# A change to a kernel

A Trainium2 kernel in Tile. Each change is traced through the code before it is run; then its result is given, and at the end why.

## The inputs

From the reference program:

~~~python
D_MODEL = 1024
BATCH = 1
SEQ = 512
DEPTH = 2
N_EVEN = (DEPTH + 1) // 2
N_ODD = DEPTH // 2
D_A = D_MODEL // 2
D_B = D_MODEL // 2
CONV_A = 31
CONV_B = 3
D_IN_EVEN = 2 * D_A + 3 * D_B
D_RNN = D_MODEL
RNN_BLOCK = 256
RNN_HEADS = D_RNN // RNN_BLOCK
CONV_C = 4
LRU_C = 8.0
N_EXPERTS = 16
N_EXPERT_GROUPS = 4
EXPERTS_PER_GROUP = N_EXPERTS // N_EXPERT_GROUPS
TOP_K = 2
D_EXPERT = D_MODEL
MOE_BLOCK = 128
LN_EPS = 1e-5
ALPHA = (2.0 * DEPTH) ** 0.25
BETA = (8.0 * DEPTH) ** -0.25
kernel_name = "hybrid_conformer_shortconv_rglru_grouped_moe_deepnorm"
_drawn_inputs = setup_inputs
def setup_inputs(seed: int = 0) -> dict:
    key = jax.random.key(seed)
    ks = jax.random.split(key, 26)
    nrm = lambda k, shape, s: jax.random.normal(k, shape, jnp.float32) * s
    a0 = jax.random.uniform(ks[19], (N_ODD, D_RNN), jnp.float32, 0.9, 0.999)
    s0 = a0 ** (1.0 / LRU_C)
    lam = jnp.log(s0) - jnp.log1p(-s0)
    return {
        "x": nrm(ks[0], (BATCH, SEQ, D_MODEL), 1.0),
        "ln1_g": 1.0 + nrm(ks[1], (DEPTH, D_MODEL), 0.02),
        "ln1_b": nrm(ks[2], (DEPTH, D_MODEL), 0.02),
        "ln2_g": 1.0 + nrm(ks[3], (DEPTH, D_MODEL), 0.02),
        "ln2_b": nrm(ks[4], (DEPTH, D_MODEL), 0.02),
        "even_w_in": nrm(ks[5], (N_EVEN, D_MODEL, D_IN_EVEN), D_MODEL ** -0.5),
        "even_a_dw": nrm(ks[6], (N_EVEN, CONV_A, D_A), CONV_A ** -0.5),
        "even_a_dw_b": nrm(ks[7], (N_EVEN, D_A), 0.02),
        "even_a_ln_g": 1.0 + nrm(ks[8], (N_EVEN, D_A), 0.02),
        "even_a_ln_b": nrm(ks[9], (N_EVEN, D_A), 0.02),
        "even_b_dw": nrm(ks[10], (N_EVEN, CONV_B, D_B), CONV_B ** -0.5),
        "even_w_out": nrm(ks[11], (N_EVEN, D_A + D_B, D_MODEL), BETA * (D_A + D_B) ** -0.5),
        "odd_w_in": nrm(ks[12], (N_ODD, D_MODEL, 2 * D_RNN), D_MODEL ** -0.5),
        "odd_c_dw": nrm(ks[13], (N_ODD, CONV_C, D_RNN), CONV_C ** -0.5),
        "odd_c_dw_b": nrm(ks[14], (N_ODD, D_RNN), 0.02),
        "odd_w_gate_a": nrm(ks[15], (N_ODD, RNN_HEADS, RNN_BLOCK, RNN_BLOCK), RNN_BLOCK ** -0.5),
        "odd_b_gate_a": nrm(ks[16], (N_ODD, RNN_HEADS, RNN_BLOCK), 0.02),
        "odd_w_gate_x": nrm(ks[17], (N_ODD, RNN_HEADS, RNN_BLOCK, RNN_BLOCK), RNN_BLOCK ** -0.5),
        "odd_b_gate_x": nrm(ks[18], (N_ODD, RNN_HEADS, RNN_BLOCK), 0.02),
        "odd_lam": lam,
        "odd_w_out": nrm(ks[20], (N_ODD, D_RNN, D_MODEL), BETA * D_RNN ** -0.5),
        "w_router": nrm(ks[21], (D_MODEL, N_EXPERTS), D_MODEL ** -0.5),
        "b_router": nrm(ks[22], (N_EXPERTS,), 0.01),
        "moe_w1": nrm(ks[23], (DEPTH, N_EXPERTS, D_MODEL, D_EXPERT), D_MODEL ** -0.5),
        "moe_w3": nrm(ks[24], (DEPTH, N_EXPERTS, D_MODEL, D_EXPERT), D_MODEL ** -0.5),
        "moe_w2": nrm(ks[25], (DEPTH, N_EXPERTS, D_EXPERT, D_MODEL), BETA * D_EXPERT ** -0.5),
    }
def setup_inputs(seed=0):
    import zlib
    import numpy as np
    out = dict(_drawn_inputs(seed))
    spreads = {}
    factors = {'even_a_ln_g': 3.03, 'even_a_ln_b': 4.335, 'odd_b_gate_a': 32.962, 'odd_b_gate_x': 8.0}
    for name, (base, spread) in spreads.items():
        noise = np.random.default_rng([zlib.crc32(name.encode()), seed]).standard_normal(out[name].shape)
        drawn = base * np.exp(spread * noise) if base else spread * noise
        out[name] = __import__('jax').numpy.asarray(drawn.astype(out[name].dtype))
    for name, factor in factors.items():
        out[name] = (out[name] * factor).astype(out[name].dtype)
    return out
~~~

## The kernel

This version passes the check below. Parts that the changes do not touch are left out, as marked.

~~~python
import math
from collections import deque
from contextlib import ExitStack
import concourse.bass as bass
import concourse.tile as tile
from concourse import mybir
from concourse.bass import ds
from concourse.masks import make_identity
from concourse._compat import with_exitstack
F32 = mybir.dt.float32
F32R = mybir.dt.float32r
BF = mybir.dt.bfloat16
I32 = mybir.dt.int32
AF = mybir.ActivationFunctionType
OP = mybir.AluOpType
AX = mybir.AxisListType
P = 128
T = 512
NT = T // P
D = 1024
KD = D // P
HALF = 512
E = 16
NG = 4
EPG = E // NG
# ... lines 26 to 122 stand in the diff
        self.dbg = dbg or {}
        self.cp = ctx.enter_context(tc.tile_pool(name="consts", bufs=1))
        self.vp = ctx.enter_context(tc.tile_pool(name="vp", bufs=NV))
        self.rp = ctx.enter_context(tc.tile_pool(name="rows", bufs=1))
        self.wp = ctx.enter_context(tc.tile_pool(name="wp", bufs=NW))
        self.sp = ctx.enter_context(tc.tile_pool(name="small", bufs=3))
# ... lines 129 to 134 stand in the diff
        return f"{s}{self.n}"
    def take(self, pool, shape, dt, s, tag):
        if self.kept is None:
            return pool.tile(list(shape), dt, name=self.nm(s), tag=tag)
        key = (tag, s, tuple(shape))
# ... lines 140 to 153 stand in the diff
    def S(self, shape, dt=F32, s="s", bufs=3):
        return self.sp.tile(shape, dt, name=self.nm(s), tag=s, bufs=bufs)
    def hilo(self, hi, lo, src, act=True):
        if act:
            self.nc.scalar.activation(hi, src, AF.Copy)
        else:
            self.nc.vector.tensor_copy(hi, src)
        self.nc.vector.tensor_tensor(lo, src, hi.bitcast(F32), op=OP.subtract)
    def identity(self):
        eye = self.W([P, P], F32, "eye")
# ... lines 164 to 166 left out
        self.ident = self.identr.bitcast(F32)
        t = self.C([P, 1])
        self.nc.scalar.activation(t, eye[:, 0:1], AF.Sigmoid)
    def consts(self):
# ... lines 171 to 174 left out
        nc.gpsimd.affine_select(out=self.tri, in_=self.ones, pattern=[[1, P]], compare_op=OP.is_gt,
                                fill=0.0, base=0, channel_multiplier=-1)
# ... lines 177 to 199 left out
    def router_weights(self, g, b):
# ... lines 201 to 219 left out
        ps = self.bank([P, 2, E])
        nc.tensor.matmul(ps, one, s, start=True, stop=True)
        v.tensor_copy(self.lb, ps)
        yield
    def param_rows(self, rows, width, q):
        src = self.V([P, 1024], F32, "prow")
        self.nc.vector.memset(src[:, 0:width], 0.0)
        o = 0
        for r in rows:
            q.dma_start(src[o:o + r.shape[0], 0:width], r)
            o += r.shape[0]
        return src, width, o
# ... lines 232 to 238 stand in the diff
    def bcast_rows(self, vec, s, q=None):
        t = self.R("in" if s[0] == "g" else "out", s)
        (q or self.nc.scalar).dma_start(t, bass.AP(tensor=vec.tensor, offset=vec.offset, ap=[[0, P], [1, D]]))
        return t
    def stats(self, parts):
        st = self.S([P, 2, 6], F32, "bst", bufs=4)
        for h, q in enumerate(parts):
            self.nc.vector.bn_stats(st[:, h], q)
        return self.moments(st[:, 0:len(parts)])
    def moments(self, st):
        nc = self.nc
        mv = self.S([P, 5], F32, "mv", bufs=4)
        nc.vector.bn_aggr(mv[:, 0:2], st)
# ... lines 252 to 254 left out
    def halves(self, z, n=HALF):
        return [z[:, h * n:(h + 1) * n] for h in range(2)]
# ... lines 257 to 263 stand in the diff
                                             x[:, (2 * b + j) * P:(2 * b + j + 1) * P], self.ident)
            res.append(ps)
        return res
    def scaled(self, ps, b, gb, on_act):
        nc = self.nc
        v = self.W([P, 2, 2 * P], F32, "xv")
# ... lines 270 to 276 left out
    def split_half(self, xT, src, b, half):
        c = slice(half * 2 * P, (half + 1) * 2 * P)
        if b not in xT:
            xT[b] = [self.V([P, 2, T], F32R, "xT") for _ in range(2)]
        hi, lo = xT[b]
# ... lines 282 to 292 left out
    def project_in(self, xT, w):
        wh, wl = w
        ps = self.bank()
# ... lines 296 to 301 left out
        ws = []
        halves[0](lambda: ws.append(get()))
        ps = [self.bank(), self.bank()]
# ... lines 305 to 315 left out
        for _ in range(min(n, len(self.wo_left))):
            self.wo[self.wo_left.pop(0)] = self.ws.get()
    def out_part(self, t, ks, mix, first, last, hs=(0, 1)):
# ... lines 319 to 325 left out
        steps = [(i, k, h) for i, k in enumerate(ks) for h in hs]
        if last and t == NT - 1:
            steps.sort(key=lambda s: s[2])
        for i, k, h in steps:
            mh, ml = mix(k, t)
            wh, wl = self.wo[k]
# ... lines 332 to 335 left out
    def out_all(self, seq, ks, mix, g, b, ops):
        ws = self.ws
        B, A = ks[:4], ks[4:]
        for w in seq.split():
# ... lines 340 to 342 left out
            elif o in "GH":
                self.out_part(n, B, mix, True, False, [int(o == "H")])
            elif o == "A":
                self.out_part(n, A, mix, False, True)
            elif o == "X":
                self.out_part(3, A[:n], mix, False, False)
            elif o == "Y":
                self.out_part(3, A[n:], mix, False, True)
            elif o == "f":
# ... lines 352 to 354 left out
            elif o == "r":
                self.router_tile(n, g, b)
            elif o == "w":
# ... lines 358 to 365 stand in the diff
            elif o == "L":
                ws.lead = n
                ws.later = []
# ... lines 369 to 371 left out
    def rows_begin(self, src):
        self.xsrc, self.xrows, self.z = src, {}, {}
        for t in range(2):
            self.rows_load(t)
    def rows_load(self, t):
        self.xrows[t] = []
        for h in range(2):
            x = self.W([P, HALF], F32, "xr")
            self.nc.scalar.dma_start(x, self.xsrc[t * P:(t + 1) * P, h * HALF:(h + 1) * HALF])
            self.xrows[t].append(x)
    def out_sum(self, t, h):
# ... lines 383 to 385 left out
        z, st = self.z[t]
# ... lines 387 to 393 left out
    def out_done(self, t):
        z, st = self.z[t]
        self.z[t] = z, self.moments(st)
        del self.xrows[t], self.po[t]
    def plan_even(self):
# ... lines 399 to 404 left out
        for idx, c in enumerate(self.order0):
            self.ws.plan_cols(self.I["even_w_in"][0], c)
            if 15 <= idx < 19:
                self.ws.plan_rows(self.I["even_w_out"][0], ks.pop(0))
        for k in ks:
            self.ws.plan_rows(self.I["even_w_out"][0], k)
    def korder(self, layer):
        return list(range(KD)) if layer else [4, 5, 6, 7, 0, 1, 2, 3]
    def conv_mixer(self, xT, first, prm, hook):
        nc, ws = self.nc, self.ws
        W_A, B_A, W_B = 0, 31, 34
        self.out_begin(self.korder(0))
# ... lines 417 to 423 stand in the diff
            for s in list(range(2, 31)) + [1]:
                if s == 1:
                    o = self.conv[i] = self.W([P, T], F32, "cacc")
                    nc.vector.tensor_copy(o[:, 0:1], acc[:, 0:1])
                nc.vector.scalar_tensor_tensor(o[:, s:], av[:, 0:T - s], prm[:, i, 30 - s:31 - s],
                                               acc[:, s:], op0=OP.mult, op1=OP.add)
                yield
        def conv_g(i, av):
            acc = self.W([P, T], F32, "cacc")
            nc.scalar.activation(acc, av, AF.Identity, bias=prm[:, i, B_A:B_A + 1],
                                 scale=prm[:, i, W_A + 30:W_A + 31])
            self.conv[i] = acc
            for s in range(1, 31):
                tmp = self.W([P, T], F32, "ctmp")
                nc.scalar.activation(tmp[:, 0:T - s], av[:, 0:T - s], AF.Copy, scale=prm[:, i, 30 - s:31 - s])
# ... lines 439 to 497 left out
    def even_out(self, prm, g, b, meanwhile):
# ... lines 499 to 501 left out
        def norm(t):
            ps = self.bank()
            for i in range(4):
                nc.tensor.transpose(ps[:, i * P:(i + 1) * P], self.conv[i][:, t * P:(t + 1) * P], self.ident)
            mv = self.stats([ps])
            nt[t] = self.W([P, HALF], F32, "nt")
            nc.vector.tensor_scalar(nt[t], ps, mv[:, 0:1], mv[:, 3:4], op0=OP.subtract, op1=OP.mult)
        def back(t):
            ps = self.bank([P, 4, P])
            for i in range(4):
                nc.tensor.transpose(ps[:, i], nt[t][:, i * P:(i + 1) * P], self.ident)
            sl = self.W([P, 4, P], F32, "sl")
            for i in range(4):
                nc.scalar.activation(sl[:, i], ps[:, i], AF.Silu,
                                     bias=prm[:, i, BE_A:BE_A + 1], scale=prm[:, i, G_A:G_A + 1])
            am[t] = self.V([P, 2, 4, P], F32R, "mixa")
            self.hilo(am[t][:, 0], am[t][:, 1], sl)
        def mix(k, t):
# ... lines 520 to 526 stand in the diff
        self.order1 = ("x0 a0 x1 i0 x2 g0 x3 y0 x4 g1 a1 x5 y1 i1 x6 g2 y2 x7 y3 g3 o y4 o y5 o y6 o y7").split()
        w_in = I["odd_w_in"][0]
        ks = self.korder(1)
        for s in self.order1:
            n = int(s[1:] or 0)
            if s[0] == "x":
                ws.plan_cols(w_in, KD + n)
            elif s[0] == "y":
                ws.plan_cols(w_in, n)
            elif s[0] in "ai":
                w = I["odd_w_gate_a" if s[0] == "a" else "odd_w_gate_x"][0]
                ws.plan(4, w[2 * n:2 * n + 2].rearrange("h (k p) n -> p (h k) n", p=P))
            elif s[0] == "o":
                ws.plan_rows(I["odd_w_out"][0], ks.pop(0))
# ... lines 541 to 562 left out
    def rglru_mixer(self, xT, first, wa, prm, hook):
        nc, ws, v, lsc = self.nc, self.ws, self.nc.vector, self.lsc
        W_C, B_C, B_GA, B_GX = 0, 4, 5, 6
        hs, self.mixo = {}, {}
        xc, xch = {}, {}
        wg = {0: [wa]}
        ys, work = {}, deque()
# ... lines 570 to 604 left out
        def gates(h):
            tp, t1 = [], []
            for i in range(2):
                j = 2 * h + i
                got = []
                for w, bias in ((wg[h // 2][0], B_GA), (wg[h // 2][1], B_GX)):
                    wh, wl = w
                    c0, k0 = i * P, 2 * (h % 2)
# ... lines 613 to 628 left out
        for pos, item in enumerate(self.order1):
# ... lines 630 to 644 left out
            elif kind == "y":
                ps = self.project_in(xT, ws.get())
                y = self.W([P, T], F32, "gy")
                nc.scalar.activation(y, ps, AF.Gelu_apprx_tanh)
                ys[n] = y
                spend(4.0)
            elif kind in "ai":
                if item != "a0":
                    wg.setdefault(n, []).append(ws.get())
            elif kind == "g":
                gates(n)
                if n % 2:
                    wg.pop(n // 2)
                spend(3.0)
            else:
                self.out_weights(1)
# ... lines 661 to 667 stand in the diff
            self.router_turn(t, h)
        self.out_done(t)
        for h in range(2):
            self.router_logits(t, h)
        store = self.router_tile(t, g, b, True)
# ... lines 673 to 690 stand in the diff
        self.rows = []
        for layer in range(2):
            pair = [self.tc.dram_tile([T + P, D], F32, name=self.nm(s)) for s in ("x1d", "acc")]
            for d in pair:
                self.nc.scalar.dma_start(d[T:T + P], src)
            self.rows.append(pair)
    def router_turn(self, t, h):
        nc = self.nc
        if h == 0:
            self.zT = self.V([P, KD, P], F32, "zT")
        z, ps = self.z[t][0], self.bank()
        for i in range(4):
            k = 4 * h + i
            nc.tensor.transpose(ps[:, i * P:(i + 1) * P], z[:, k * P:(k + 1) * P], self.ident)
        nc.scalar.activation(self.zT[:, 4 * h:4 * h + 4].rearrange("p k n -> p (k n)"), ps, AF.Copy)
# ... lines 706 to 708 left out
    def router_tile(self, t, g, b, last=False):
# ... lines 710 to 721 left out
        parts = list(zip(self.halves(x1), self.halves(g), self.halves(b)))
# ... lines 723 to 738 left out
    def route(self, meanwhile):
# ... lines 740 to 748 left out
        lg = self.logit.rearrange("p t (g e) -> p (t g) e", g=NG)
# ... lines 750 to 781 left out
        v.tensor_reduce(gm[:, :, 1:2], tg(ge), axis=AX.X, op=OP.max)
        v.tensor_tensor(tg(ge), tg(ge), gm[:, :, 1:2].broadcast_to([P, NT, NG]), op=OP.is_equal)
# ... lines 784 to 790 stand in the diff
        for t in range(NT):
            nc.tensor.matmul(ps[:, 1, 0], self.ones, ab[:, t], start=(t == 0), stop=(t == NT - 1))
        self.pos = self.S([P, NT, E], F32, "pos", bufs=1)
        v.scalar_tensor_tensor(self.pos, ps[:, 0], 1.0, ab, op0=OP.add, op1=OP.mult)
# ... lines 795 to 826 left out
    def slots(self, cols, between=None):
        return self.slot_rows(cols, [self.one_hot(pos) for pos, _ in cols], between)
    def one_hot(self, pos, eng=None):
        S = self.W([P, NT, P], BF, "S")
        for t in range(NT):
            (eng or self.nc.vector).tensor_scalar(S[:, t], self.iota, pos[:, t:t + 1], None, op0=OP.is_equal)
        return S
# ... lines 834 to 840 stand in the diff
        res = [(ii[:, i:i + 1], sg[:, i:i + 1]) for i in range(n)]
        mid = 6 if between is None else 3
        for i, ((_, aux), S) in enumerate(zip(cols, hot)):
# ... lines 844 to 846 left out
        v.tensor_tensor(u[:, 0:n], u[:, 0:n], ps[:, :, 0], op=OP.add)
# ... lines 848 to 854 stand in the diff
        return res
    def gather(self, slot):
        xe = self.R("in", "xe")
        self.nc.gpsimd.indirect_dma_start(
# ... lines 859 to 926 stand in the diff
        for h in range(2):
            nc.scalar.activation(y[:, h * HALF:(h + 1) * HALF], ys[h], AF.Identity, scale=slot[1])
        nc.gpsimd.indirect_dma_start(
# ... lines 930 to 995 stand in the diff
                    nc.vector.memset(it, 0.0)
                    self.kept = {}
# ... lines 998 to 1005 stand in the diff
        nc.gpsimd.iota(it, pattern=[[1, T]], base=0, channel_multiplier=0, allow_small_or_imprecise_dtypes=True)
        self.place = self.W([P, T], F32R, "place")
        tf = self.S([P, 1], F32, "tok", bufs=1)
        nc.vector.tensor_copy(tf, tok)
        nc.vector.tensor_scalar(self.place, it, tf, None, op0=OP.is_equal)
    def base_begin(self):
        nc = self.nc
        self.bz, self.bs, self.bp, self.yhl, self.bst = [], {}, {}, {}, {}
        for t in range(NT):
            z = self.V([P, D], F32, "az")
            self.nc.gpsimd.dma_start(z, self.acc[t * P:(t + 1) * P])
            self.bz.append(z)
    def base_split(self, t):
        z = self.bz[t]
        h, l = self.V([P, D], F32R, "azh"), self.V([P, D], F32R, "azl")
        self.nc.scalar.activation(h, z, AF.Copy)
        self.nc.gpsimd.tensor_tensor(l, z, h.bitcast(F32), op=OP.subtract)
        self.bs[t] = (h, l)
        self.bz[t] = None
    def base_mm(self, t, h):
        ps = self.bp[t, h] = self.bank()
        for i, q in enumerate(self.bs[t]):
            self.nc.tensor.matmul(ps, self.identr, q[:, h * HALF:(h + 1) * HALF], start=(i == 0), stop=False)
    def share(self, h, ps, gate):
        hi, lo = self.W([P, HALF], F32R, "yh"), self.W([P, HALF], F32R, "yl")
        self.nc.scalar.activation(hi, ps, AF.Copy, scale=gate)
        self.nc.vector.scalar_tensor_tensor(lo, ps, gate, hi.bitcast(F32), op0=OP.mult, op1=OP.subtract)
        self.yhl[h] = (hi, lo)
    def total_half(self, t, h):
        ps = self.bp[t, h]
        for i, q in enumerate(self.yhl[h]):
            self.nc.tensor.matmul(ps, self.place[:, t * P:(t + 1) * P], q, start=False, stop=(i == 1))
        if h == 0:
            self.bst[t] = self.S([P, 2, 6], F32, "bst", bufs=4)
        self.nc.vector.bn_stats(self.bst[t][:, h], ps)
# ... lines 1041 to 1043 left out
    def extra(self, layer, it):
        nc, v, I = self.nc, self.nc.vector, self.I
# ... lines 1046 to 1056 left out
        er = nc.gpsimd.value_load(ei[0:1, 0:1], min_val=0, max_val=E - 1)
        v.tensor_scalar(g[:, 3:4], g[:, 0:1], -1.0, float(E), op0=OP.mult, op1=OP.add)
        v.tensor_scalar(f[:, 1], self.desc, g[:, 3:4], None, op0=OP.is_equal)
        t = self.W([P, NT, E], F32, "xp")
        v.tensor_tensor(t, self.pos, f[:, 1:2].broadcast_to([P, NT, E]), op=OP.mult)
        pos = self.S([P, NT], F32, "xpos", bufs=1)
        v.tensor_reduce(pos, t, axis=AX.X, op=OP.add)
        v.tensor_scalar(pos, pos, g[:, 2:3], None, op0=OP.add)
        ax = self.W([P, NT, 6, E], F32, "xax")
# ... lines 1066 to 1068 left out
        v.tensor_reduce(af, ax, axis=AX.X, op=OP.add)
        a6 = self.S([P, NT, 6], BF, "xa6", bufs=1)
# ... lines 1071 to 1082 stand in the diff
            self.nc.vector.tensor_copy(t[:, i], self.aux[:, i].rearrange("p e c -> p c e"))
        return t.rearrange("p t c e -> p (t c) e")
@with_exitstack
def build(ctx, tc, I, out, dbg=None, stop=None):
    k = Trunk(ctx, tc, I, out, dbg)
    nc = tc.nc
    ctx.enter_context(tc.manual_schedule())
    ws = k.ws
    k.identity()
    xt = []
    def load(ts):
        for t in ts:
            x = k.V([P, D], F32, "x")
            nc.sync.dma_start(x, I["x"][0][t * P:(t + 1) * P])
            xt.append(x)
# ... lines 1098 to 1106 stand in the diff
    load((2, 3))
    ws.pump(4)
    rows0 = k.param_rows([I["even_a_dw"][0], I["even_a_dw_b"], I["even_a_ln_g"], I["even_a_ln_b"],
                          I["even_b_dw"][0]], 512, nc.gpsimd)
    rows1 = k.param_rows([I["odd_c_dw"][0], I["odd_c_dw_b"], I["odd_b_gate_a"].rearrange("o h n -> o (h n)"),
                          I["odd_b_gate_x"].rearrange("o h n -> o (h n)"), I["odd_lam"],
                          I["ln2_g"][0:1], I["ln2_b"][0:1], I["ln1_g"], I["ln1_b"]], 1024, nc.gpsimd)
    xT = {}
    def half(h, weights=None):
        for b, ps in enumerate(k.turn_half(xt[2 * h:2 * h + 2])):
# ... lines 1117 to 1121 left out
    ws.cap = 4
    first, xT = k.project_first(xT, ws.get, (lambda w: half(0, w), lambda: half(1)))
    ws.lead = 2
    ws.ahead()
    prm, prm1 = k.C([P, 4, 37]), k.C([P, KD, 14])
    steps = []
    def hook(idx):
        if idx == 1:
            k.channel_params(*rows0, prm)
        if idx == 2:
            ws.low(nc.gpsimd)
            ws.cap = 18
        if idx == 3:
            k.consts()
            k.dram_rows(rows1[0])
        if idx == 5:
            k.channel_params(*rows1, prm1)
            steps.append(k.router_weights(prm1[:, :, 10:11], prm1[:, :, 12:13]))
            next(steps[0])
        if idx in (8, 10):
            next(steps[0])
            ws.lead = 3
        if idx == 12:
# ... lines 1145 to 1151 stand in the diff
    xT = None
# ... lines 1153 to 1159 stand in the diff
    g1 = b1 = None
    k.moe(0, lambda: None)
    x2d = tc.dram_tile([T, D], F32, name="x2d")
    xT, ns, mvs = {}, [], []
    gb = prm1[:, :, 8:10]
    def normalise(t):
        pss, mv = mvs[t]
        nc.vector.scalar_tensor_tensor(mv[:, 4:5], mv[:, 0:1], -1.0, mv[:, 3:4], op0=OP.mult, op1=OP.mult)
        n = k.V([P, D], F32, "n2")
        for q, ps in zip(k.halves(n), pss):
            nc.scalar.activation(q, ps, AF.Identity, bias=mv[:, 4:5], scale=mv[:, 3:4])
        ns.append(n)
# ... lines 1172 to 1178 left out
    ws.lead = 1
    turned = [k.turn_half(ns[2 * h:2 * h + 2]) for h in range(2)]
    wa = []
    def get():
        w = ws.get()
        if not wa:
            wa.append(ws.get())
        return w
    def half(h, weights=None):
# ... lines 1188 to 1190 left out
        for b in range(KD // 2 + 2):
            if b < KD // 2:
                v.append(k.scaled(turned[h][b], b, gb, h == 1))
            if b > 1:
                k.split_half(xT, v[b - 2], b - 2, h)
    def second():
        half(1)
        ws.low(nc.vector)
        ws.lead = 2
        ws.ahead()
    first, xT = k.project_first(xT, get, (lambda w: half(0, w), second))
    ws.lead = 2
    g2 = k.bcast_rows(I["ln2_g"][0], "g2")
    b2 = k.bcast_rows(I["ln2_b"][0], "b2")
    for t in range(NT):
        nc.gpsimd.tensor_tensor(ns[t], ns[t], g2, op=OP.mult)
# ... lines 1207 to 1213 stand in the diff
        if item == "x3":
            ws.lead = 3
            steps.append(k.router_weights(prm1[:, :, 11:12], prm1[:, :, 13:14]))
            next(steps[0])
        if item in ("x6", "x7"):
            next(steps[0])
        if item == "y0":
# ... lines 1221 to 1226 stand in the diff
    k.rglru_mixer(xT, first, wa[0], prm1, hook)
    xT = None
    ws.low(nc.vector)
    ws.lead = 0
    k.rows_begin(x2d)
    k.odd_out(late[0], late[1])
    late.clear()
    gb = []
    def last_loads():
        gb.append(k.bcast_rows(I["ln2_g"][1], "g2", nc.sync))
        gb.append(k.bcast_rows(I["ln2_b"][1], "b2", nc.sync))
# ... lines 1238 to 1240 left out
    for t in range(NT + 2):
        if t < NT:
            todo.append(k.total(t))
        if 0 < t <= NT:
            pss, mv = todo[t - 1]
# ... lines 1246 to 1259 left out
_OUT = ((1, 512, 1024), 'float32')
def kernel(**inputs):
# ... lines 1262 to 1272 left out
    shape, dtype = _OUT
# ... lines 1274 to 1278 left out
~~~

## The check

Each version is built for the chip and then run in the instruction-level simulator with its race detector on. The run must end, and the outputs must be finite and agree with the reference within bounds. A version can fail by a data race, a semaphore race, a deadlock, NaN or inf, wrong values, a read of memory that it has not written, or a refusal by the build. The simulator fills memory that was never written with NaN and refuses most reads of bytes that still belong to an earlier tile. Tile gives a tile its slot at its first write; tiles of one tag take their slots in the order in which the code first writes them, while other ready work may be reordered; a deadlock over slots is found when the kernel is built.

## Change 1, to the kernel above

~~~diff
--- before.py
+++ after.py
@@ -26,97 +26,147 @@
 EPS = 1e-5
 ALPHA = 4.0 ** 0.25
 LRU_C = 8.0
-NV = 42
+NV = 21
 NW = 12
 def pt(ap, p=P):
     return ap.rearrange("(k p) n -> p k n", p=p)
 class Stream:
-    def __init__(self, k, cap, q):
+    def __init__(self, k, cap, q, raws=1 << 30, his=1 << 30):
         self.k, self.cap, self.q = k, cap, q
         self.queue, self.live, self.ready = deque(), deque(), deque()
         self.lead = self.loads = self.splits = self.held = 0
-        self.lates = deque()
+        self.raws, self.his = raws, his
         self.later = None
         self.low(k.nc.vector)
-    def tile(self, n, dt, s):
-        return self.k.V([P, D], dt, s).rearrange("p (n c) -> p n c", n=n)
-    def plan(self, n, src, late=False):
-        self.queue.append((n, src, late))
+    def tile(self, big, n, dt, s):
+        t = self.k.V8([P, 2 * D], dt, s) if big else self.k.V([P, D], dt, s)
+        return t.rearrange("p (n c) -> p n c", n=n)
+    def plan(self, n, src, big=False):
+        self.queue.append((n, src, big))
     def plan_cols(self, w, c):
         self.plan(KD, pt(w)[:, :, c * P:(c + 1) * P])
     def plan_rows(self, w, k):
         self.plan(1, pt(w)[:, k:k + 1])
-    def plan_expert(self, w1, w3, w2, halves=False, late=()):
-        u = 0
-        for h in range(2):
-            for k in range(0, KD, 2):
-                for w in (w1, w3):
-                    self.plan(2, pt(w)[:, k:k + 2, h * HALF:(h + 1) * HALF], u in late)
-                    u += 1
-        if halves:
-            for h in range(2):
-                for k in range(0, KD, 2):
-                    self.plan(2, pt(w2)[:, k:k + 2, h * HALF:(h + 1) * HALF])
-        else:
-            for k in range(KD):
-                self.plan_rows(w2, k)
+    def plan_up(self, w, j):
+        self.plan(2, w[2 * j * P:2 * (j + 1) * P].rearrange("(p i) n -> p i n", i=2), True)
+    def plan_half(self, w, j, c):
+        self.plan(4, w[4 * j * P:4 * (j + 1) * P].rearrange("(p i) n -> p i n", i=4)[:, :, c * HALF:(c + 1) * HALF], True)
+    def plan_experts(self, ws, halves=True):
+        self.plan_up(ws[0][0], 0)
+        for e, (w1, w3, w2) in enumerate(ws):
+            for j in range(1, 4):
+                self.plan_up(w1, j)
+            for j in range(4):
+                self.plan_up(w3, j)
+            if e + 1 < len(ws):
+                self.plan_up(ws[e + 1][0], 0)
+            for j in range(4):
+                if halves and e + 1 == len(ws):
+                    self.plan_half(w2, j % 2, j // 2)
+                else:
+                    self.plan_up(w2, j)
     def pump(self, cap=None):
-        while self.queue and self.held < (self.cap if cap is None else cap):
-            n, src, late = self.queue.popleft()
-            if late:
-                self.live.append((n, None, []))
-                self.lates.append((src, self.live[-1][2]))
-                continue
-            raw = self.tile(n, F32, f"raw{self.loads % 6}")
+        cap = self.cap if cap is None else cap
+        while self.queue and self.held + 1 + self.queue[0][2] <= cap:
+            n, src, big = self.queue.popleft()
+            raw = self.tile(big, n, F32, f"raw{self.loads % self.raws}" if self.raws < 99 else "raw")
             self.loads += 1
             self.q.dma_start(raw, src)
-            self.live.append((n, raw, [raw]))
-            self.held += 1
-    def late(self, n):
-        for _ in range(min(n, len(self.lates))):
-            src, parts = self.lates.popleft()
-            for i in range(2):
-                parts.append(self.k.W([P, HALF], F32, "rawh"))
-                self.q.dma_start(parts[i], src[:, i])
+            self.live.append((n, raw, big))
+            self.held += 1 + big
     def split(self):
         if not self.live:
-            self.pump(1)
-        n, raw, parts = self.live.popleft()
-        wh = self.tile(n, F32R, f"wh{self.splits % 3}")
-        wl = self.tile(n, F32R, f"wl{self.splits % 3}")
+            self.pump(2)
+        n, raw, big = self.live.popleft()
+        i = self.splits % self.his if self.his < 99 else ""
+        wh, wl = self.tile(big, n, F32R, f"wh{i}"), self.tile(big, n, F32R, f"wl{i}")
         self.splits += 1
-        if raw is None:
-            his = [wh[:, i] for i in range(2)]
-            los = [wl[:, i] for i in range(2)]
+        self.held -= 1 + big
+        self.k.nc.scalar.activation(wh, raw, AF.Copy)
+        if self.later is None:
+            self.lower(wl, raw, wh)
+        elif big:
+            self.later += [(wl[:, i], raw[:, i], wh[:, i]) for i in range(n)]
         else:
-            self.held -= 1
-            his, los = [wh], [wl]
-        for lo, p, hi in zip(los, parts, his):
-            self.k.nc.scalar.activation(hi, p, AF.Copy)
-        for piece in zip(los, parts, his):
-            if self.later is None:
-                self.lower(*piece)
-            else:
-                self.later.append(piece)
-        self.lo.rotate(-1)
+            self.later.append((wl, raw, wh))
         self.pump()
         return wh, wl
     def lower(self, wl, raw, wh):
         self.lo[0].tensor_tensor(wl, raw, wh.bitcast(F32), op=OP.subtract)
+        self.lo.rotate(-1)
     def low(self, *engines):
         self.lo = deque(engines)
     def lows(self):
         for piece in self.later:
             self.lower(*piece)
-            self.lo.rotate(-1)
         self.later = None
+    def next(self):
+        return self.ready.popleft() if self.ready else self.split()
     def get(self):
-        w = self.ready.popleft() if self.ready else self.split()
+        w = self.next()
         self.ahead()
         return w
     def ahead(self):
         while len(self.ready) < self.lead and (self.live or self.queue):
             self.ready.append(self.split())
+class Block:
+    def __init__(self, k, ws, cols=2):
+        self.k, self.nc, self.ws, self.cols = k, k.nc, ws, cols
+        self.hm, self.hts = [None] * 2, {}
+    def turned(self, x, n, step):
+        ps = self.k.bank([P, 4, P])
+        v = x.rearrange("p (j c i) -> p j i c", c=P, i=step)
+        for q in range(4):
+            self.nc.tensor.transpose(ps[:, q], v[:, q // step, q % step], self.k.ident)
+        return ps
+    def rows_in(self, xe):
+        t = self.k.V8([P, 2, KD, P], F32R, "xe")
+        for h in range(2):
+            ps = self.turned(xe[:, h * HALF:(h + 1) * HALF], 4, 2)
+            self.k.hilo(t[:, 0, 4 * h:4 * h + 4], t[:, 1, 4 * h:4 * h + 4], ps)
+        self.xs = [(t[:, 0, i], t[:, 1, i]) for i in range(KD)]
+    def unit(self, pss, stat, w, first, last, after=None):
+        wh, wl = w
+        n = len(stat)
+        steps = [(a, q, i, j) for a, q in ((0, wh), (1, wh), (0, wl)) for i in range(n) for j in range(len(pss))]
+        if after is not None:
+            steps.sort(key=lambda s: s[3])
+        for c, (a, q, i, j) in enumerate(steps):
+            self.nc.tensor.matmul(pss[j], stat[i][a], q[:, i, j * HALF:(j + 1) * HALF],
+                                  start=(first and i == 0 and a == 0 and q is wh),
+                                  stop=(last and i == n - 1 and q is wl))
+            if after is not None and c % (3 * n) == 3 * n - 1:
+                after(j)
+    def w1(self, j, w=None, after=None):
+        if j == 0:
+            self.p1 = [self.k.bank(s=f"p1{h}") for h in range(2)]
+        self.unit(self.p1, self.xs[2 * j:2 * j + 2], w or self.ws.get(), j == 0, j == 3, after)
+        if j == 3:
+            for h in range(2):
+                self.hm[h] = self.k.W([P, HALF], F32, f"hs{h}")
+                self.nc.scalar.activation(self.hm[h], self.p1[h], AF.Silu)
+            self.p1 = None
+    def w3(self, j):
+        if j == 0:
+            self.p3 = [self.k.bank(s=f"p3{h}") for h in range(2)]
+        def after(h):
+            self.nc.vector.tensor_tensor(self.hm[h], self.hm[h], self.p3[h], op=OP.mult)
+        self.unit(self.p3, self.xs[2 * j:2 * j + 2], self.ws.get(), j == 0, j == 3, after if j == 3 else None)
+    def turn(self, h):
+        ps = self.turned(self.hm[h], 4, self.cols)
+        m = [self.k.W([P, 4, P], F32R, f"ht{h}{s}") for s in "hl"]
+        self.k.hilo(*m, ps)
+        for i in range(4):
+            self.hts[4 * h + i] = (m[0][:, i], m[1][:, i])
+    def w2(self, j):
+        if j == 0:
+            self.ys = [self.k.bank(s=f"p1{h}") for h in range(2)]
+        w = self.ws.get()
+        if self.cols == 2:
+            self.unit(self.ys, [self.hts[2 * j + i] for i in range(2)], w, j == 0, j == 3)
+        else:
+            c, r = j // 2, j % 2
+            self.unit([self.ys[c]], [self.hts[4 * r + i] for i in range(4)], w, r == 0, r == 1)
 class Trunk:
     def __init__(self, ctx, tc, I, out, dbg=None):
         self.tc, self.nc, self.I, self.out = tc, tc.nc, I, out
@@ -129,6 +179,7 @@
         self.pp = ctx.enter_context(tc.tile_pool(name="psum", bufs=8, space=bass.MemoryType.PSUM))
         self.n = 0
         self.kept = None
+        self.spare = {}
         self.ws = Stream(self, 4, self.nc.sync)
     def nm(self, s):
         self.n += 1
@@ -140,14 +191,30 @@
         if key not in self.kept:
             self.kept[key] = pool.tile(list(shape), dt, name=self.nm(s), tag=tag)
         return self.kept[key]
+    def V8(self, shape, dt=F32, s="v"):
+        return self.take(self.vp, shape, dt, s, "v")
     def V(self, shape, dt=F32, s="v"):
-        return self.take(self.vp, shape, dt, s, "v")
+        half = self.spare.pop(s, None)
+        if half is None:
+            t = self.V8([P, 2, D], dt, s)
+            half, self.spare[s] = t[:, 0], t[:, 1]
+        if len(shape) == 3:
+            half = half.rearrange("p (a b) -> p a b", a=shape[1])
+        elif len(shape) == 4:
+            half = half.rearrange("p (a b c) -> p a b c", a=shape[1], b=shape[2])
+        return half
     def W(self, shape, dt=F32, s="w"):
         return self.take(self.wp, shape, dt, s, "w")
     def R(self, which, s="r"):
         return self.take(self.rp, [P, D], F32, s, which)
     def bank(self, shape=(P, HALF), s="b"):
-        return self.take(self.pp, shape, F32, s, "b")
+        ps = self.take(self.pp, (P, HALF), F32, s, "b")
+        n = math.prod(shape[1:])
+        if len(shape) == 3:
+            return ps[:, 0:n].rearrange("p (a b) -> p a b", a=shape[1])
+        if len(shape) == 4:
+            return ps[:, 0:n].rearrange("p (a b c) -> p a b c", a=shape[1], b=shape[2])
+        return ps
     def C(self, shape, dt=F32, s="c"):
         n = self.nm(s)
         return self.cp.tile(shape, dt, name=n, tag=n)
@@ -232,7 +299,7 @@
     def channel_params(self, src, width, n, res):
         nc = self.nc
         for c0 in range(0, width // P, 4):
-            ps = self.bank([P, 4, P], "pp")
+            ps = self.bank([P, 4, P])
             for c in range(4):
                 nc.tensor.transpose(ps[:, c], src[:, (c0 + c) * P:(c0 + c + 1) * P], self.ident)
             nc.vector.tensor_copy(res[:, c0:c0 + 4, :], ps[:, :, 0:n])
@@ -257,7 +324,7 @@
     def turn_half(self, xs):
         res = []
         for b in range(KD // 2):
-            ps = self.bank([P, 2, 2 * P], "xp")
+            ps = self.bank([P, 2, 2 * P])
             for j in range(2):
                 for t, x in enumerate(xs):
                     self.nc.tensor.transpose(ps[:, j, t * P:(t + 1) * P],
@@ -358,8 +425,6 @@
                 self.out_weights(n)
             elif o == "R":
                 self.router_begin()
-            elif o == "l":
-                ws.late(n)
             elif o == "c":
                 ws.cap = n
                 ws.pump()
@@ -417,7 +482,7 @@
         self.mixb, self.conv = {}, {}
         todo, active = deque(), []
         def conv_v(i, av):
-            acc = self.bank(s="cv")
+            acc = self.bank()
             nc.scalar.activation(acc, av, AF.Identity, bias=prm[:, i, B_A:B_A + 1],
                                  scale=prm[:, i, W_A + 30:W_A + 31])
             o = acc
@@ -520,7 +585,7 @@
             if k < 4:
                 return am[t][:, 0, k], am[t][:, 1, k]
             return tuple(self.mixb[k][:, j, t * P:(t + 1) * P] for j in range(2))
-        seq = ("n0 n1 B0 k0 n2 B1 k1 n3 B2 m k2 G3 w1 k3 H3 c23 A0 f0 l0 R A1 f1 l2 r0 A2 f2 l2 r1 c27 X2 r2 c28 L3 Y2")
+        seq = ("n0 n1 B0 k0 n2 B1 k1 n3 B2 m k2 G3 w1 k3 H3 c22 A0 f0 R A1 f1 r0 A2 f2 r1 c24 X2 r2 c25 L2 Y2")
         self.out_all(seq, self.korder(0), mix, g, b, {"n": norm, "k": back, "m": lambda n: meanwhile()})
     def plan_odd(self):
         I, ws = self.I, self.ws
@@ -661,7 +726,7 @@
         spend(1000)
     def out_end(self, t, g, b):
         ws = self.ws
-        ws.cap = 27 if self.rows else 27
+        ws.cap = 24
         ws.pump()
         for h in range(2):
             self.out_sum(t, h)
@@ -673,18 +738,15 @@
         def meanwhile():
             ws.ahead()
             store()
-            ws.late(len(ws.lates))
-            ws.cap = 27 if self.rows else 27
             ws.pump()
-            ws.lead = 2
         self.route(meanwhile)
     def odd_out(self, g, b):
         def mix(k, t):
             return tuple(self.mixo[k][:, j, t * P:(t + 1) * P] for j in range(2))
-        seq = ("c16 B0 B1 B2 G3 w1 H3 c24 A0 f0 l0 R A1 f1 l2 r0 A2 f2 l2 r1 c24 X2 r2 c28 L3 Y2")
+        seq = ("c12 B0 B1 B2 G3 w1 H3 c20 A0 f0 R A1 f1 r0 A2 f2 r1 c22 X2 r2 c24 L2 Y2")
         self.out_all(seq, self.korder(1), mix, g, b, {})
     def router_begin(self):
-        self.lg = self.bank([P, NT, E], "lg")
+        self.lg = self.bank([P, NT, E])
         self.logit = self.S([P, NT, E], F32, "pos", bufs=1)
         self.x1d, self.acc = self.rows.pop(0)
     def dram_rows(self, src):
@@ -784,7 +846,7 @@
         ab = s(4, BF)
         v.tensor_tensor(ab, f, b(ge, EPG), op=OP.mult)
         ab = ab.rearrange("p (t g) e -> p t (g e)", g=NG)
-        ps = self.bank([P, 2, NT, E], "ps")
+        ps = self.bank([P, 2, NT, E])
         nc.tensor.matmul(ps[:, 0], self.tri, ab, start=True, stop=False)
         for t in range(1, NT):
             nc.tensor.matmul(ps[:, 0, t:], self.ones, ab[:, 0:NT - t], start=False, stop=(t == NT - 1))
@@ -834,7 +896,7 @@
     def slot_rows(self, cols, hot, between=None):
         nc, v = self.nc, self.nc.vector
         n = len(cols)
-        ps = self.bank([P, n, 6], "sl")
+        ps = self.bank([P, n, 6])
         ii = self.S([P, 4], I32, "ii", bufs=8)
         u = self.S([P, 4], F32, "su", bufs=3)
         sg = self.S([P, 4], F32, "sg", bufs=8)
@@ -848,7 +910,7 @@
         v.tensor_tensor(ii[:, 0:n], u[:, 0:n], ps[:, :, 1], op=OP.add)
         if between is not None:
             between(res)
-            ps = self.bank([P, n, 6], "sl")
+            ps = self.bank([P, n, 6])
             for t in range(NT):
                 nc.tensor.matmul(ps[:, 0, mid:], S[:, t], aux(t)[:, mid:], start=(t == 0), stop=(t == NT - 1))
         v.tensor_reduce(sg[:, 0:n], ps[:, :, 3:6], axis=AX.X, op=OP.add)
@@ -859,68 +921,6 @@
             out=xe, out_offset=None, in_=self.x1d[:, :],
             in_offset=bass.IndirectOffsetOnAxis(ap=slot[0], axis=0))
         return xe
-    def expert_in(self, xe):
-        nc = self.nc
-        th = self.V([P, KD, P], F32R, "xeh")
-        tl = self.V([P, KD, P], F32R, "xel")
-        for h in range(2):
-            ps = self.bank([P, 4, P])
-            for i in range(4):
-                k = 4 * h + i
-                nc.tensor.transpose(ps[:, i], xe[:, k * P:(k + 1) * P], self.ident)
-            self.hilo(th[:, 4 * h:4 * h + 4], tl[:, 4 * h:4 * h + 4], ps)
-        return th, tl
-    def mm_unit(self, pss, stat, w, first, last):
-        nc = self.nc
-        wh, wl = w
-        n = len(stat)
-        for a, q, end in ((0, wh, False), (1, wh, False), (0, wl, True)):
-            for i in range(n):
-                for j, ps in enumerate(pss):
-                    nc.tensor.matmul(ps, stat[i][a], q[:, i, j * HALF:(j + 1) * HALF],
-                                     start=(first and i == 0 and a == 0 and not end),
-                                     stop=(last and i == n - 1 and end))
-    def expert(self, xeT, get, hook, halves=False):
-        nc = self.nc
-        th, tl = xeT
-        xs = [(th[:, k], tl[:, k]) for k in range(KD)]
-        hts, hm, ys = {}, {}, None
-        def hidden(h, p1, p3):
-            s = self.W([P, HALF], F32, f"hs{h}")
-            nc.scalar.activation(s, p1, AF.Silu)
-            nc.vector.tensor_tensor(s, s, p3, op=OP.mult)
-            hm[h] = s
-        def turn(h):
-            ps = self.bank([P, 4, P])
-            for i in range(4):
-                nc.tensor.transpose(ps[:, i], hm[h][:, i * P:(i + 1) * P], self.ident)
-            m = [self.W([P, 4, P], F32R, f"ht{h}{s}") for s in "hl"]
-            self.hilo(*m, ps)
-            for i in range(4):
-                hts[4 * h + i] = (m[0][:, i], m[1][:, i])
-        for u in range(24):
-            w = get()
-            if u < 16:
-                h, k, which = u // 8, u % 8 // 2 * 2, u % 2
-                if u % 8 == 0:
-                    p13 = [self.bank(s="p1"), self.bank(s="p3")]
-                self.mm_unit([p13[which]], xs[k:k + 2], w, k == 0, k == KD - 2)
-                if u % 8 == 7:
-                    hidden(h, *p13)
-            else:
-                if u == 16:
-                    ys = [self.bank(s="y0"), self.bank(s="y1")]
-                if halves:
-                    k = (u - 16) % 4 * 2
-                    self.mm_unit([ys[(u - 16) // 4]], [hts[k], hts[k + 1]], w, k == 0, k == KD - 2)
-                else:
-                    self.mm_unit(ys, [hts[u - 16]], w, u == 16, u == 23)
-            if u == 11:
-                turn(0)
-            if u == 17:
-                turn(1)
-            hook(u, ys)
-        return ys
     def scatter(self, ys, slot):
         nc = self.nc
         y = self.R("out", "y")
@@ -930,66 +930,73 @@
             out=self.acc[:, :], out_offset=bass.IndirectOffsetOnAxis(ap=slot[0], axis=0),
             in_=y, in_offset=None, compute_op=OP.add)
     def moe(self, layer, loaded):
-        nc, tc = self.nc, self.tc
-        slots, nxt = {}, {}
+        nc, tc, ws = self.nc, self.tc, self.ws
+        slots, hot = {}, []
         def fill(es, between=None, hot=None):
             cols = [(self.pos[:, :, e], lambda t, e=e: self.aux[:, t, e]) for e in es]
             res = self.slot_rows(cols, hot, between) if hot else self.slots(cols, between)
             slots.update(zip(es, res))
+        xe = []
         def first(res):
-            nxt["xe"] = self.gather(res[0])
-            self.ws.low(nc.gpsimd)
-            self.ws.lows()
-            self.ws.low(nc.vector)
+            xe.append(self.gather(res[0]))
+            ws.low(nc.gpsimd, nc.vector)
+            ws.lows()
+            ws.low(nc.vector)
             self.gates_out()
         fill([0], first)
         self.extra_blocks()
         fill([1, 2, 3])
-        nxt[0] = self.expert_in(nxt.pop("xe"))
-        self.ws.cap = 33
-        self.ws.pump()
+        nxt = Block(self, ws)
+        nxt.rows_in(xe.pop())
+        ws.cap = 20
+        ws.pump()
+        nxt.w1(0)
         for e in range(E):
-            def hook(u, ys):
-                if u == 0 and e + 1 < E:
-                    nxt["xe"] = self.gather(slots[e + 1])
-                if u == 0 and e % 4 == 1 and e + 3 < E:
-                    nxt["hot"] = [self.one_hot(self.pos[:, :, i], nc.gpsimd) for i in range(e + 3, e + 7)]
-                if u == 14 and e % 4 == 1 and e + 3 < E:
-                    fill(list(range(e + 3, e + 7)), hot=nxt.pop("hot"))
-                if u == 20 and e + 1 < E:
-                    nxt[e + 1] = self.expert_in(nxt.pop("xe"))
-                if e == E - 2:
-                    if u == 0:
-                        self.ws.cap = 12
-                    if u == 20:
-                        self.place_rows(slots[E - 1][0])
-                if e == E - 1:
-                    gate = slots[E - 1][1]
-                    if u == 5:
-                        self.base_begin()
-                    if 17 <= u < 21:
-                        self.base_split(u - 17)
-                    if u == 16:
-                        loaded()
-                    if u == 20:
-                        self.share(0, ys[0], gate)
-                    if u == 22:
-                        for t in range(NT):
-                            self.base_mm(t, 0)
-                    if u == 21:
-                        self.ws.lead = 0
-                    if u == 23:
-                        for t in range(NT):
-                            self.total_half(t, 0)
-                    if u == 23:
-                        for t in range(NT - 1):
-                            self.base_mm(t, 1)
-                        self.share(1, ys[1], gate)
-                        self.base_mm(NT - 1, 1)
-                        self.ws.lead = 4
-                        self.ws.later = []
-                        self.ws.ahead()
-            ys = self.expert(nxt.pop(e), self.ws.get, hook, e == E - 1)
+            cur, last = nxt, e == E - 1
+            if not last:
+                xe = self.gather(slots[e + 1])
+            if e < 12:
+                q = e // 4 * 4 + 4 + 2 * (e % 4)
+                if e % 4 < 2:
+                    hot += [self.one_hot(self.pos[:, :, i], nc.gpsimd) for i in (q, q + 1)]
+                if e % 4 == 2:
+                    q = e // 4 * 4 + 4
+                    fill(list(range(q, q + 4)), hot=hot)
+                    hot = []
+            if e == E - 2:
+                ws.cap = 10
+            cur.w1(1)
+            cur.w1(2)
+            if last:
+                self.base_begin()
+            cur.w1(3)
+            cur.w3(0)
+            cur.w3(1)
+            if not last:
+                nxt = Block(self, ws, 4 if e == E - 2 else 2)
+                nxt.rows_in(xe)
+            cur.w3(2)
+            cur.w3(3)
+            cur.turn(0)
+            if last:
+                cur.turn(1)
+                for t in range(2):
+                    self.base_split(t)
+            else:
+                nxt.w1(0, ws.next(), lambda h: h or cur.turn(1))
+                ws.ahead()
+            cur.w2(0)
+            if last:
+                loaded()
+                self.base_split(2)
+            cur.w2(1)
+            if e == E - 2:
+                self.place_rows(slots[E - 1][0])
+            if last:
+                break
+            cur.w2(2)
+            cur.w2(3)
+            self.scatter(cur.ys, slots.pop(e))
             if e == E - 2:
                 with tc.If(self.nextra > 0):
                     it = self.S([P, 1], F32, "it", bufs=1)
@@ -998,8 +1005,24 @@
                     with tc.For_i(0, self.nextra, 1):
                         self.extra(layer, it)
                     self.kept = None
-            if e < E - 1:
-                self.scatter(ys, slots.pop(e))
+        gate = slots[E - 1][1]
+        self.base_split(3)
+        self.share(0, cur.ys[0], gate)
+        ws.lead = 1
+        cur.w2(2)
+        ws.lead = 0
+        for t in range(NT):
+            self.base_mm(t, 0)
+        cur.w2(3)
+        for t in range(NT):
+            self.total_half(t, 0)
+        for t in range(NT - 1):
+            self.base_mm(t, 1)
+        self.share(1, cur.ys[1], gate)
+        self.base_mm(NT - 1, 1)
+        ws.lead = 4
+        ws.later = []
+        ws.ahead()
     def place_rows(self, tok):
         nc = self.nc
         it = self.W([P, T], F32, "it")
@@ -1071,12 +1094,17 @@
         v.tensor_copy(a6, af)
         slot, = self.slots([(pos, lambda t: a6[:, t])])
         xe = self.gather(slot)
-        st = Stream(self, 4, nc.gpsimd)
-        st.lead = 2
-        st.plan_expert(*(I[n][layer][ds(er, 1)].rearrange("o k n -> (o k) n")
-                         for n in ("moe_w1", "moe_w3", "moe_w2")))
+        st = Stream(self, 4, nc.gpsimd, 5, 2)
+        st.lead = 1
+        st.plan_experts([[I[n][layer][ds(er, 1)].rearrange("o k n -> (o k) n")
+                          for n in ("moe_w1", "moe_w3", "moe_w2")]], False)
         st.pump()
-        self.scatter(self.expert(self.expert_in(xe), st.get, lambda u, ys: None), slot)
+        b = Block(self, st)
+        b.rows_in(xe)
+        for step in (b.w1, b.w3, b.turn, b.w2):
+            for j in range(2 if step == b.turn else 4):
+                step(j)
+        self.scatter(b.ys, slot)
     def auxT(self):
         t = self.W([P, NT, 6, E], F32, "xat")
         for i in range(NT):
@@ -1098,9 +1126,7 @@
     load((0, 1))
     k.plan_even()
     for layer in range(2):
-        for e in range(E):
-            ws.plan_expert(I["moe_w1"][layer][e], I["moe_w3"][layer][e], I["moe_w2"][layer][e], e == E - 1,
-                           [u - 24 * e for u in (5, 10, 15, 25)])
+        ws.plan_experts([[I[n][layer][e] for n in ("moe_w1", "moe_w3", "moe_w2")] for e in range(E)])
         if layer == 0:
             k.plan_odd()
     ws.pump(1)
@@ -1145,7 +1171,7 @@
             ws.lead = 2
             ws.low(nc.gpsimd, nc.vector)
         if idx == 14:
-            ws.cap = 18
+            ws.cap = 12
         if idx == 19:
             ws.lead = 0
     k.conv_mixer(xT, first, prm, hook)
@@ -1153,7 +1179,7 @@
     g1 = k.bcast_rows(I["ln1_g"][0], "g1")
     b1 = k.bcast_rows(I["ln1_b"][0], "b1")
     ws.low(nc.vector)
-    ws.lead, ws.cap = 0, 21
+    ws.lead, ws.cap = 0, 15
     k.rows_begin(I["x"][0])
     ws.pump()
     k.even_out(prm, g1, b1, lambda: k.lru_scale(prm1[:, :, 7]))
@@ -1207,7 +1233,7 @@
         nc.gpsimd.tensor_tensor(ns[t], ns[t], b2, op=OP.add)
         nc.gpsimd.dma_start(x2d[t * P:(t + 1) * P], ns[t])
     ns = mvs = turned = g2 = b2 = None
-    ws.cap = 10
+    ws.cap = 8
     ws.low(nc.vector)
     late, steps = [], []
     def hook(item):
@@ -1221,6 +1247,8 @@
             ws.low(nc.gpsimd, nc.vector)
         if item == "y3":
             ws.lead = 2
+        if item == "y6":
+            ws.lead, ws.cap = 1, 6
         if item == "y4":
             late.append(k.bcast_rows(I["ln1_g"][1], "g1"))
             late.append(k.bcast_rows(I["ln1_b"][1], "b1"))
~~~

### Trace

1. Hunks in order.
- `NV` 42 to 21, with `V8` tiles of [P, 2·D]. `Stream` gets `big` units, `raws`/`his` name counts, and loses `late`.
- New `Block` replaces `expert_in`, `mm_unit` and `expert`. `V` cuts two halves from one 8 KiB tile, keyed by `s`. `bank` always takes a (P, 512) tile and views it.
- Bank names dropped; the `l` op dropped; caps and leads changed in both `seq` strings, `out_end`, hooks and `build`.
- `moe` is reordered: the next block's `w1(0)` runs before the current `w2`. `extra` uses a `Stream` with 5 raws and 2 hi/lo pairs.

2. Space. 42·4 KiB = 21·8 KiB = 168 KiB, so the pool does not grow. `V` halves: `t[:, 0]` is [P, 1024], then rearranged for 3-D and 4-D shapes; `mixa` [P, 2, 4, P] is 1024 elements, which fits. `spare` is keyed by `s` only; a name would have to change dtype to clash, and `raw` is F32 while `wh`, `wl`, `xT`, `mixa` are F32R throughout.

3. Do weight rows meet the right activation columns? `plan_up` puts row 256j+2p+i at partition p, index i. `turned(..., 4, 2)` forms `p (j c i)` with c=128, i=2, so block q of half h is column 512h+256(q//2)+2c+q%2, stored as `xs[4h+q]`. Then `xs[2J+i]` is 256J+2c+i: equal. For `hts` with cols 2 the same holds. With cols 4, j has one value, and `hts[4h+i]` is 512h+4c+i. `plan_half(w2, j % 2, j // 2)` gives rows 512r+4p+i, column half c; `w2` computes `c, r = j // 2, j % 2` and reads `q[:, i, 0:512]`. Equal again. Cols 4 is given at e=14 to the block consumed as e=15, exactly the expert planned in halves.

4. Plan order against use. Planned: w1(0) of expert 0; then per e: w1 1..3, w3 0..3, next w1(0), w2 0..3. Used: `nxt.w1(0)` before the loop, then `w1(1..3)`, `w3(0..3)`, `nxt.w1(0, ws.next(), ...)`, `w2(0..3)`. First, middle and last trips agree; e=15 has no next w1 in either. In `extra` one expert, w1 0..3, w3, w2, also agrees, with `halves` False and cols 2.

5. Accumulation flags. In `unit`, first step is a=0, wh, i=0 for each j, and `start` holds there only. `stop` needs wl and i=n-1, once per bank. Sorting by j is stable, so after every 3n steps one bank is complete; `after(0)` then runs `cur.turn(1)`, `after(1)` returns 1. The sort in `w3(3)` lets the multiply read `p3[h]` only after its bank's last matmul. For the last `w2`, r=0 starts and r=1 stops. The Trainium skill's PSUM page says a `first_mm` clears the whole bank's bits; every open group here has its own bank, so none is cleared by another.

6. PSUM slots. Mid expert: p1 2, freed by Silu; p3 2; turning 1 or 2; next p1 2; ys 2: at most 8. Tail: ys[0] is consumed by `share(0)`, `bp[t,0]` 4, ys[1] 1, `bp[0..2,1]` 3 = 8; `share(1)` frees ys[1] before `base_mm(3, 1)`. During `extra`: outer next p1 2, kept names b, p10, p11, p30, p31 = 5, total 7. The single kept "b" serves slot rows and turns in sequence, each copied out before the next write. Some bank uses in `extra` are left out.

7. V slots in the experts. Cap 20 is 10 raws; lead 2 plus the one in use is 6; two `xe`: 18 of 21. At the If: cap 10 gives 5 raws, ready 4, next `xe` 1 = 10; inside, 5 raws, wh0, wl0, wh1, wl1, `xe` = 10. Sum 20. Twelve splits in e=14 are enough to drain the 20 units to the cap. In `extra` lead 1 and two hi/lo names: the third split writes wh0 after the first unit's matmuls were issued, so the reuse has its readers behind it in program order.

8. Last expert. `az` 2, `azh` 2, `azl` 2, raws 5, weights 6: 17. `lead = 1` before `w2(2)`: ready already holds units 2 and 3, so no odd-layer weight is split early; `lead = 0` at `w2(3)`. Ready is empty when `later = []`.

9. Pairing in the mixers can strand halves. Even layer: the rows planned among columns are weights 16, 18, 20, 22, each paired with a column weight: 8 tiles. With mixb 2 and mixa 2 that is 12; before `w1`, raws 24..27 and 5 big make 7: 19. At `w1`, wh and wl of 24 add 2: 21. The pump then sees 13+2 ≤ 15 and asks for a 22nd tile. Does anything that frees one need a later new tile? `k3` writes the second half of an existing mixa tile, and `H3` reads only tiles already placed, after which B's 8 go. The blocked load sits on the sync queue, which holds no work that `H3` needs. It is a stall, no cycle.

10. Odd mixer, at y2 (weight 13, lead 3): xT 4, a1/i1 4, weights 13..16 span 3 pairs = 6, raws 17..24 span 5, mixo about 1, xch about 1, `hv` 1: 22. Its new raw also waits at worst on the y2 matmuls, which need nothing new. At y6 cap 6, lead 1: xT 4, mixo 4, outs 8, raws 4, `hv` 1 = 21. The mixo and xch allocations are left out, so the last unit is not certain. After `L2` in either layer: raws 12 plus 2 not yet lowered, wh 2, A weights 2, a mix tile or more, zT 1; about 20.

11. Even conv at cap 18, lead 3: n=9 holds raws 13..27 in 8 tiles and one big, weights 6, xT 4 = 19, with up to 2 mixb. It closes at 21.

12. Slots and W. One-hots: e=0 gives 4, 5; e=1 gives 6, 7; `fill` at e=2; first use is the gather at e=3. e=8, 9, 10 serve 12..15, so `place_rows` at e=14 has its row. W peak: hot 4, hs 2, ht 4 = 10 of 12. `gather` for e+1 writes "in" after `rows_in` of e has read it. New gpsimd work is SBUF only.

13. Weighing. Layout, order, flags and bank counts all close. The riskiest new access is the half-tile sharing under the reduced caps; `self.held + 1 + self.queue[0][2] <= cap`, with cap 6 at y6, keeps it from a cycle in the printed lines. The residual risk is a slot deadlock in unseen mixer lines. The forecast is a pass.

Verdict before the run: it passes the check (chance of passing: 70 in 100).

### Result

The version deadlocked.

~~~text
DeadlockException: Deadlock detected!
Tile mixa195_1372 (needed by I-1373, InstActivation from kernel.py::225) is waiting for a slot of tag 'v' of pool 'vp' (bufs=21); all of that tag's slots are held by mixa176_1236, mixb107_773, mixb140_1038, raw105_745, raw120_874, raw150_1094, raw162_1170, raw163_1172, raw67_451, raw81_554, raw93_653, wh124_915, wh131_984, wh138_1033, wh145_1080, wh152_1121, wl125_916, wl132_985, wl139_1034, wl146_1081, wl153_1122.
Tile b199_1400 (needed by I-1401, InstMatmult from kernel.py::400) is waiting for a slot of tag 'b' of pool 'psum' (bufs=8); all of that tag's slots are held by b172_1200, b173_1201, b181_1252, b182_1253, b189_1303, b190_1304, b196_1375, b197_1388.
If the tiles on a line above must be live at the same time, raise bufs= for their tag or give some of them another tag.
  line 1303, in kernel: with _tile.TileContext(nc) as tc:
~~~

## Why change 1 failed

Another version passed the same check. Against the failing version:

~~~diff
--- before.py
+++ after.py
@@ -948,7 +948,7 @@
         fill([1, 2, 3])
         nxt = Block(self, ws)
         nxt.rows_in(xe.pop())
-        ws.cap = 20
+        ws.cap = 22
         ws.pump()
         nxt.w1(0)
         for e in range(E):
@@ -1094,7 +1094,7 @@
         v.tensor_copy(a6, af)
         slot, = self.slots([(pos, lambda t: a6[:, t])])
         xe = self.gather(slot)
-        st = Stream(self, 4, nc.gpsimd, 5, 2)
+        st = Stream(self, 4, nc.gpsimd, 3, 2)
         st.lead = 1
         st.plan_experts([[I[n][layer][ds(er, 1)].rearrange("o k n -> (o k) n")
                           for n in ("moe_w1", "moe_w3", "moe_w2")]], False)
@@ -1171,7 +1171,7 @@
             ws.lead = 2
             ws.low(nc.gpsimd, nc.vector)
         if idx == 14:
-            ws.cap = 12
+            ws.cap = 10
         if idx == 19:
             ws.lead = 0
     k.conv_mixer(xT, first, prm, hook)
@@ -1179,7 +1179,7 @@
     g1 = k.bcast_rows(I["ln1_g"][0], "g1")
     b1 = k.bcast_rows(I["ln1_b"][0], "b1")
     ws.low(nc.vector)
-    ws.lead, ws.cap = 0, 15
+    ws.lead, ws.cap = 0, 13
     k.rows_begin(I["x"][0])
     ws.pump()
     k.even_out(prm, g1, b1, lambda: k.lru_scale(prm1[:, :, 7]))
@@ -1233,7 +1233,7 @@
         nc.gpsimd.tensor_tensor(ns[t], ns[t], b2, op=OP.add)
         nc.gpsimd.dma_start(x2d[t * P:(t + 1) * P], ns[t])
     ns = mvs = turned = g2 = b2 = None
-    ws.cap = 8
+    ws.cap = 6
     ws.low(nc.vector)
     late, steps = [], []
     def hook(item):
@@ -1248,7 +1248,7 @@
         if item == "y3":
             ws.lead = 2
         if item == "y6":
-            ws.lead, ws.cap = 1, 6
+            ws.lead, ws.cap = 1, 4
         if item == "y4":
             late.append(k.bcast_rows(I["ln1_g"][1], "g1"))
             late.append(k.bcast_rows(I["ln1_b"][1], "b1"))
~~~

Tag `v` needs 22 tiles where `NV = 21`. At `k2` the message lists eight raws, five `wh`, five `wl`, two `mixb` and `mixa176`. `back(2)` then asks for a second pair tile, `mixa195`.

The raws fit the caps. Weight 24 is already split under `lead = 2`, so three small raws sit in two tiles, plus four big ones: held 11 under cap 12. `ws.lead, ws.cap = 0, 15` admits two more, 13 and then 15, likely `raw162` and `raw163`. The total is 8 + 10 + 2 + 2 = 22.

The wait closes into a cycle. The activation I-1373 blocks ScalarE, so the Silus of `k3` behind it never empty their bank (likely `b197`). The eight banks stay full and `b199` (likely `H3`) gets none. The B weights are free only after `H3`, and further splits also queue behind I-1373. The deciding rule comes from the message and the code: all slots of a tag are held while their release lies behind the blocked write.

The repair's `ws.lead, ws.cap = 0, 13` with `ws.cap = 10` at `idx == 14` gives held 9, then 13. That is three small and five big raws, seven tiles, and 21 in all. This cures the cycle, with no slot to spare. Cap 13 alone also counts to 21 (not run).

On a chip. The build stops while the instructions are being ordered, so no program exists and nothing reaches a chip.

The trace in hindsight. Step 9 went wrong. It took "raws 24..27" as unsplit and gave the weights "8 tiles". While `lead` is still 2, `get` calls `ahead`, which splits past weight 23 before `idx == 19` sets `lead` to 0. The held weights therefore take ten tiles. It also counted five big raws before `w1`, where cap 15 admits six beside three small ones.

So it placed 19 tiles before `w1` and saw the 22nd as a harmless load. The 22nd is the activation's own output at `k2`.

Its close, "`H3` reads only tiles already placed", ignored that `H3` needs a PSUM bank. B0 to B2 hold six, `G3` one and `k3` one, and the `k3` bank is emptied only by ScalarE, behind the blocked write. Step 6 counted only experts, tail and `extra`, never this point of `seq`. The `seq` string, `back` and the two caps are printed. Step 13 rested its pass on the same count.

To carry over. When a prefetch cap is retuned for paired tiles, count at each first write every half-used tile and every weight that the lead has already split. If the count exceeds the slots, follow what queues behind the blocked write on its engine, PSUM banks included, before calling it a stall.
